# A change to a kernel

A Trainium2 kernel in Tile. Each change is traced through the code before it is run; then its result is given, and at the end why.

## The inputs

From the reference program:

~~~python
D_MODEL = 1024
BATCH = 1
SEQ = 512
DEPTH = 2
HEAD_DIM = 64
FOX_HEADS = 8
NSA_HEADS = 8
NSA_KV_HEADS = 2
NSA_GROUP = NSA_HEADS // NSA_KV_HEADS
CMP_BLOCK = 32
CMP_STRIDE = 16
CMP_HIDDEN = 4 * HEAD_DIM
SEL_BLOCK = 64
SEL_TOPK = 16
WINDOW = 512
Q_BLOCK = 128
ROPE_THETA = 500000.0
ROPE_DIM = HEAD_DIM // 4
D_FF = 4 * D_MODEL
RMS_EPS = 1e-6
FORGET_BIAS_INIT = 3.0
FORCE_SCORE = 1e6
NEG_BIG = -1e30
FOX_W = FOX_HEADS * HEAD_DIM
NSA_W = NSA_HEADS * HEAD_DIM
KV_W = NSA_KV_HEADS * HEAD_DIM
SPLITS = (FOX_W, FOX_W, FOX_W, FOX_HEADS, NSA_W, 6 * KV_W, 3 * NSA_HEADS, D_MODEL, D_MODEL)
D_IN = sum(SPLITS)
kernel_name = 'hybrid_fox_nsa_block'
_drawn_inputs = setup_inputs
def setup_inputs(seed: int = 0) -> dict:
    key = jax.random.key(seed)
    ks = jax.random.split(key, 17)
    f32 = jnp.float32
    nrm = lambda k, shape, fan_in: jax.random.normal(k, shape, f32) * fan_in ** -0.5
    return {
        'x': jax.random.normal(ks[0], (BATCH, SEQ, D_MODEL), f32),
        'norm_mix': 1.0 + 0.02 * jax.random.normal(ks[1], (DEPTH, D_MODEL), f32),
        'w_in': nrm(ks[2], (DEPTH, D_MODEL, D_IN), D_MODEL),
        'b_forget': FORGET_BIAS_INIT + 0.1 * jax.random.normal(ks[3], (DEPTH, FOX_HEADS), f32),
        'cmp_pos': 0.02 * jax.random.normal(ks[4], (DEPTH, 2, CMP_BLOCK, HEAD_DIM), f32),
        'cmp_w1': nrm(ks[5], (DEPTH, 2, CMP_BLOCK * HEAD_DIM, CMP_HIDDEN), CMP_BLOCK * HEAD_DIM),
        'cmp_b1': 0.02 * jax.random.normal(ks[6], (DEPTH, 2, CMP_HIDDEN), f32),
        'cmp_w2': nrm(ks[7], (DEPTH, 2, CMP_HIDDEN, HEAD_DIM), CMP_HIDDEN),
        'cmp_b2': 0.02 * jax.random.normal(ks[8], (DEPTH, 2, HEAD_DIM), f32),
        'w_o_fox': nrm(ks[9], (DEPTH, FOX_W, D_MODEL), FOX_W),
        'w_o_nsa': nrm(ks[10], (DEPTH, NSA_W, D_MODEL), NSA_W),
        'w_out': nrm(ks[11], (DEPTH, D_MODEL, D_MODEL), D_MODEL),
        'norm_mlp': 1.0 + 0.02 * jax.random.normal(ks[12], (DEPTH, D_MODEL), f32),
        'w_up': nrm(ks[13], (DEPTH, D_MODEL, D_FF), D_MODEL),
        'w_down': 0.5 * nrm(ks[14], (DEPTH, D_FF, D_MODEL), D_FF),
        'norm_final': 1.0 + 0.02 * jax.random.normal(ks[15], (D_MODEL,), f32),
    }
def setup_inputs(seed=0):
    import zlib
    import numpy as np
    out = dict(_drawn_inputs(seed))
    spreads = {}
    factors = {'norm_mix': 6.233,
     'b_forget': 3.511,
     'cmp_pos': 8.0,
     'cmp_b1': 8.0,
     'cmp_b2': 7.141,
     'norm_mlp': 3.565,
     'norm_final': 2.855}
    for name, (base, spread) in spreads.items():
        noise = np.random.default_rng([zlib.crc32(name.encode()), seed]).standard_normal(out[name].shape)
        drawn = base * np.exp(spread * noise) if base else spread * noise
        out[name] = __import__('jax').numpy.asarray(drawn.astype(out[name].dtype))
    for name, factor in factors.items():
        out[name] = (out[name] * factor).astype(out[name].dtype)
    return out
~~~

## The kernel

This version passes the check below. Parts that the changes do not touch are left out, as marked.

~~~python
from collections import deque
from contextlib import ExitStack
import numpy as np
import concourse.bacc as bacc
import concourse.bass as bass
import concourse.tile as tile
from concourse import mybir
# ... lines 8 to 13 stand in the diff
L = 2
D = 1024
T = 512
KT = D // 128
NB = T // 128
HD = 64
NEG = -1e30
BIG = 3.0e38
SWAP = [8, 9, 10, 11, 12, 13, 14, 15, 0, 1, 2, 3, 4, 5, 6, 7] + list(range(16, 32))
C_QA, C_KA, C_VA, C_F, C_QB = 0, 512, 1024, 1536, 1544
C_KC, C_VC, C_KS, C_VS, C_KW, C_VW = (2056 + 128 * i for i in range(6))
C_G, C_GA, C_GB = 2824, 2848, 3872
COLS = dict(b1=4, b2k=1, pos_k=16, pos_v=16, w2k=256, w2v=128, bf=8, b2v=64)
OFF, N_SMALL = {}, 0
for _n, _w in COLS.items():
    OFF[_n] = N_SMALL
    N_SMALL += _w
CONST = dict(ident=128, mask=512, cmask=128, rowv=4, ccmp=32, scmp=32)
COFF, N_CONST = {}, 0
for _n, _w in CONST.items():
    COFF[_n] = N_CONST
    N_CONST += _w
def rope_tables(pos):
    inv = np.float32(500000.0) ** (-np.arange(8, dtype=np.float32) / np.float32(8))
    ang = pos.astype(np.float32)[:, None] * inv.astype(np.float32)[None, :]
    cos, sin = np.cos(ang).astype(np.float32), np.sin(ang).astype(np.float32)
    c = np.ones((HD, len(pos)), np.float32)
    s = np.zeros((HD, len(pos)), np.float32)
    c[:8], c[8:16] = cos.T, cos.T
    s[:8], s[8:16] = -sin.T, sin.T
    return np.concatenate([c, c]), np.concatenate([s, s])
def constants():
    t = {}
    p = np.arange(128)
    t["ident"] = np.eye(128, dtype=np.float32)
    m = np.zeros((128, T), np.float32)
    m[:, 384:] = np.where(p[None, :] > p[:, None], NEG, 0.0)
    t["mask"] = m
    q = np.arange(NB)[None, :] * 128 + p[:, None]
    end = np.arange(32) * 16 + 31
    ok = (end[None, None, :] <= q[:, :, None]) & (np.arange(32) < 31)[None, None, :]
    t["cmask"] = np.where(ok, 0.0, NEG).astype(np.float32).reshape(128, 128)
    t["rowv"] = (q >= 31).astype(np.float32)
    cc, cs = rope_tables(np.arange(32) * 16 + 31)
    t["ccmp"], t["scmp"] = cc, cs
    return t
def col_blocks(w):
    k, m = w.shape
    return np.ascontiguousarray(w.reshape(k // 128, 128, m // 128, 128).transpose(2, 1, 0, 3))
def row_chunks(w):
    return np.ascontiguousarray(w.reshape(4, 2, 128, w.shape[1]).transpose(0, 2, 1, 3))
def layout(a):
    d = {}
    d["xT"] = np.ascontiguousarray(a["x"].reshape(T, D).T.reshape(KT, 128, T))
    wb, wva, wg2, wo, wout, wup, wt, w1, small = ([] for _ in range(9))
    for l in range(L):
        w = a["w_in"][l]
        order = []
        for p in range(4):
            order += [C_KA + 128 * p, C_QA + 128 * p]
        order += [C_KC, C_VC, C_KS, C_KW] + [C_QB + 128 * p for p in range(4)]
        order += [C_GA + 128 * m for m in range(8)] + [C_GB + 128 * m for m in range(8)]
        cols = np.concatenate([np.arange(c, c + 128) for c in order])
        wb.append(col_blocks(w[:, cols]))
        wva.append(row_chunks(w[:, C_VA:C_VA + 512]))
        g2 = np.concatenate([w[:, C_VS:C_VS + 128], w[:, C_VW:C_VW + 128],
                             w[:, C_F:C_F + 8], w[:, C_G:C_G + 24]], axis=1)
        wg2.append(row_chunks(g2))
        both = []
        for name in ("w_o_fox", "w_o_nsa"):
            b = col_blocks(a[name][l])
            both.append(b.reshape(4, 2, 128, 4 * 128).transpose(0, 2, 1, 3))
        wo.append(np.stack(both))
        wout.append(col_blocks(a["w_out"][l]))
        wup.append(col_blocks(a["w_up"][l]))
        wd = a["w_down"][l]
        e = wd.reshape(4, 2, 2, 2, 128, 2, 512)
        wt.append(np.stack([e[:, :, :, k, :, d].transpose(0, 1, 3, 2, 4).reshape(4, 2, 128, 1024)
                            for k, d in ((0, 0), (0, 1), (1, 1), (1, 0))], 1))
        w1.append(a["cmp_w1"][l].reshape(2, 8, 2, 128, 256).transpose(0, 1, 3, 2, 4))
# ... lines 94 to 103 left out
        small.append(np.concatenate([s[n] for n in COLS], axis=1))
# ... lines 105 to 115 left out
def run(*gens):
    for g in gens:
        for _ in g:
            pass
class Body:
    def __init__(self, ctx, tc, nc, a):
        self.tc, self.nc, self.a = tc, nc, a
        P = lambda name, bufs, **kw: ctx.enter_context(tc.tile_pool(name=name, bufs=bufs, **kw))
        self.cp = P("cp", 1)
        self.sb = P("sb", 1)
        self.sm = P("sm", 1)
        self.ps = P("ps", 2, space=bass.MemoryType.PSUM)
        self.dp = P("dp", 1, space=bass.MemoryType.DRAM)
    BUFS = dict(raw=2, wh=2, wl=2, uh=8, ul=8, oh=8, ol=8, va=4, kd=2, q2=3, vn=1, e=2, t2=13, tmp=3,
                hl=1, r=1, crs=2, sx=4, small=1, cc=1, s4=8, e0=2, big=1, kcz=1, g4=2)
    MOVED = ("hl", "kd", "q2")
    def t(self, tag, shape, dt=F32, name=None):
        pool = self.sm if tag in self.MOVED else self.sb
        return pool.tile(shape, dt, name=name or tag, tag=tag, bufs=self.BUFS[tag])
    def p(self, tag):
        return self.ps.tile([128, 512], F32, name="ps_" + tag, tag=tag, bufs=2)
    def fetch(self):
        if self.plan and self.plan[0] is not None:
            src, n = self.plan.popleft()
            tag = self.raws.popleft() if self.raws else "raw"
            raw = self.t(tag, [128, 1024], name="raw")
            self.nc.sync.dma_start(raw[:, :n], src)
            self.loaded.append((raw, src, n))
    def convert(self):
# ... lines 145 to 149 left out
        raw, src, n = self.loaded.popleft()
# ... lines 151 to 155 left out
        nc.scalar.copy(h[:, :n], raw[:, :n])
        nc.vector.tensor_tensor(lo[:, :n], raw[:, :n], h[:, :n].bitcast(F32), op=OP.subtract)
        self.split.append((h, lo, src, n))
        self.fetch()
    def weights(self, src, n=1024):
        if not self.split:
            self.convert()
        h, lo, s, m = self.split.popleft()
        assert str(s) == str(src) and m == n, (s, src, n)
# ... lines 165 to 170 left out
    def gemm(self, ps, w, k0, xs, ks=8, start=True, stop=True):
        h, lo = w
        mm = self.nc.tensor.matmul
        for i in range(ks):
            xh, xl = xs[i]
            c = slice((k0 + i) * 128, (k0 + i + 1) * 128)
# ... lines 177 to 184 left out
    def block(self, src, xs, done, tag="mm"):
        w = self.weights(src)
        ps = self.p(tag)
        yield from self.gemm(ps, w, 0, xs)
        done(ps)
    def make_u(self, x, g, k):
        nc = self.nc
        h = self.t("uh", [128, T], F32R)
        lo = self.t("ul", [128, T], F32R)
        nc.scalar.activation(h, x, AF.Copy, scale=g[:, k:k + 1])
        nc.vector.scalar_tensor_tensor(lo, x, g[:, k:k + 1], h.bitcast(F32), op0=OP.mult, op1=OP.subtract)
# ... lines 196 to 215 left out
    def table(self, f, after):
        self.nc.scalar.activation(self.t("s4", [128, 1], name="warm"), after[:, :1], f)
    def rstd(self, acc, tags=("O", "O"), wait=iter(()), exp=True, copy=True):
        nc = self.nc
        n = acc[0].shape[-1] // 128
        ps = self.p(tags[0])
        for b in range(n):
            for i, t in enumerate(acc):
                nc.tensor.matmul(ps[:, 2 * b:2 * b + 2], t[:, b * 128:(b + 1) * 128],
                                 self.ones2, start=i == 0, stop=i == len(acc) - 1)
        v, s, y, z = (self.t("s4", [128, NB], name=k)[:, :n] for k in "vsyz")
        nc.vector.tensor_scalar(v, ps[:, 0:2 * n:2], 1.0 / D, 1e-6, op0=OP.mult, op1=OP.add)
        nc.scalar.activation(s, v, AF.Sqrt)
        if exp:
            self.table(AF.Exp, s)
        nc.vector.reciprocal(y, s)
        nc.vector.tensor_mul(z, y, y)
        nc.vector.scalar_tensor_tensor(z, z, -0.5, v, op0=OP.mult, op1=OP.mult)
        rc = self.t("g4", [128, NB], name="rcol")[:, :n]
# ... lines 235 to 237 left out
        ps = self.p(tags[1])[:, :128 * n]
        for b in range(n):
            nc.tensor.matmul(ps[:, b * 128:(b + 1) * 128], rc[:, b:b + 1].to_broadcast([128, 128]), self.ident,
                             start=True, stop=True)
        if not copy:
            return ps, rc
        R = self.t("r", [128, T], name="R")[:, :128 * n]
        nc.scalar.copy(R, ps)
        return R, rc
    CHUNKS = ((0, 1, 2, 3), (2, 3, 0, 1))
    def token_proj(self, srcs, n, banks, u, chunks):
        mm = self.nc.tensor.matmul
        for c in chunks:
            first = len(srcs[c]) == 2
            parts = []
            for j in range(2):
                if len(u) <= 2 * c + j:
                    self.first_u(u, 2 * c + j)
                if first:
                    h, lo = self.weights(srcs[c][j], n)
                    parts.append((h[:, :n], lo[:, :n]))
            if not first:
                h, lo = self.weights(srcs[c][0], 2 * n)
                if len(srcs[0]) == 2 and c == 1:
                    self.setup()
                parts = [(h[:, j * n:(j + 1) * n], lo[:, j * n:(j + 1) * n]) for j in range(2)]
            for j in range(2):
                uh, ul = u[2 * c + j]
                h, lo = parts[j]
                first, last = c == chunks[0] and j == 0, c == chunks[-1] and j == 1
                for b in range(NB):
                    s = slice(b * 128, (b + 1) * 128)
                    mm(banks[b][:, :n], uh[:, s], h, start=first, stop=False)
                    mm(banks[b][:, :n], uh[:, s], lo, start=False, stop=False)
                    mm(banks[b][:, :n], ul[:, s], h, start=False, stop=last)
                if j == 0:
                    self.ahead()
                yield
    def roped(self, ps):
        nc = self.nc
        sh = self.t("tmp", [128, T])
        nc.vector.stream_shuffle(sh, ps, SWAP)
        o = self.t("tmp", [128, T])
        nc.vector.tensor_mul(o, ps, self.CRS[:, 0])
        nc.vector.tensor_tensor(sh, sh, self.CRS[:, 1], op=OP.mult)
        nc.vector.tensor_tensor(o, o, sh, op=OP.add)
        return o
    def scaled(self, ps):
        o = self.t("tmp", [128, T])
        self.nc.vector.tensor_mul(o, ps, self.R)
        return o
    def hilo(self, x, scale, hl=None):
        nc = self.nc
        if hl is None:
            h, lo = (self.t("sx", [128, T], F32R, name="qs") for _ in range(2))
        else:
            h, lo = hl[:, 0], hl[:, 1]
        nc.scalar.activation(h, x, AF.Copy, scale=scale)
        nc.vector.scalar_tensor_tensor(lo, x, scale, h.bitcast(F32), op0=OP.mult, op1=OP.subtract)
        return h, lo
    def k_pair(self, x, fox=None, branch=None):
        hl = self.t("hl", [128, 2, T], F32R)
        self.hilo(x, 1.0, hl)
        if branch == 1:
            for e in range(2):
                for f in range(2):
                    self.nc.gpsimd.dma_start(self.kk[f * 64:(f + 1) * 64, :, e, 1].bitcast(F32),
                                             hl[e * 64:(e + 1) * 64, :, :128].bitcast(F32))
        kd = self.t("kd", [128, 2, 2, T], F32R)
        for e in range(2):
            for f in range(2):
                (self.nc.gpsimd if branch == 1 else self.nc.sync).dma_start(
                    kd[f * 64:(f + 1) * 64, e].bitcast(F32), hl[e * 64:(e + 1) * 64].bitcast(F32))
            if fox is not None:
                h = 2 * fox + e
                for f in range(2):
                    self.nc.sync.dma_start(kd[64 + f:65 + f, e, 1].rearrange("p (b t) -> p b t", b=NB).bitcast(F32),
                                           self.CC[32 * f + h:32 * f + h + 25:8].bitcast(F32))
        if branch == 0:
            for e in range(2):
                self.nc.gpsimd.tensor_copy(self.kk[:, :, e, 0], kd[:, e, :, :128].bitcast(F32))
        return kd
    def q_pair(self, x, fox=False):
        hl = self.hilo(x, 0.125, self.t("hl", [128, 2, T], F32R) if fox else None)
        q2 = self.t("q2", [128, 2, T], F32R)
        for e in range(2):
            for f in range(2):
                self.nc.sync.dma_start(q2[f * 64:(f + 1) * 64, e].bitcast(F32),
                                         hl[f][e * 64:(e + 1) * 64].bitcast(F32))
        if not fox:
            self.qs.append(hl)
            return q2
        qx = []
        for e in range(2):
            t = self.t(("oh", "ol")[e], [128, T], F32R, name="qx")
            self.nc.gpsimd.memset(t[64:128].bitcast(F32), 0.0)
            self.nc.gpsimd.memset(t[64:66].bitcast(F32), 1.0)
# ... lines 335 to 355 stand in the diff
            qs = q[:, i * 128:(i + 1) * 128]
            keys = k[:, :, :w]
            nc.tensor.matmul(ps[:, :w], qs, keys[:, 0], start=True, stop=False)
# ... lines 359 to 394 stand in the diff
        if u.get("first", True):
            u["O"][0] = self.p("O")
        O = u["O"][0]
# ... lines 398 to 404 stand in the diff
                nc.tensor.matmul(O[:, T - n:], v, pt[g][f][:, o:o + n],
                                 start=first and b == 0 and f == 0, stop=last and b == 3 and f == 1)
            yield
        if "after" in u:
            u["after"]()
    def out_half(self, O, o, e):
        nc = self.nc
        t = self.t("tmp", [128, T])
        s, f = slice(64 * e, 64 * e + 64), slice(64 * (1 - e), 64 * (1 - e) + 64)
        nc.scalar.copy(t[s], O[f])
        nc.vector.tensor_add(o[s], O[s], t[s])
    def out_pair(self, o):
        nc = self.nc
        h = self.t("oh", [128, T], F32R)
        lo = self.t("ol", [128, T], F32R)
        nc.scalar.copy(h, o)
        nc.vector.tensor_sub(lo, o, h.bitcast(F32))
        return h, lo
    def attend(self, units, fill, rate, lead):
        n = len(units)
        owed = 0.0
        for _ in range(lead):
            next(fill)
        for t in range(n + 2):
            gens = []
            if t < n:
                while not units[t]["ready"]():
                    next(fill)
                gens.append(self.scores(units[t]))
            if 1 <= t <= n:
                gens.append(self.transposes(units[t - 1]))
            if t >= 2:
                gens.append(self.values(units[t - 2]))
            while gens:
                for g in list(gens):
                    try:
                        next(g)
                    except StopIteration:
                        gens.remove(g)
                owed += rate
                while owed >= 1.0:
                    owed -= 1.0
                    next(fill, None)
        run(fill)
    def softmax_part(self, e, ps, sums):
        nc = self.nc
        mx = self.t("s4", [128, 1], name="mx")
        with self.tc.high_priority(20):
            nc.vector.tensor_tensor_reduce(e, ps, self.mask[:, T - e.shape[-1]:], -1.0, BIG, OP.add, OP.min, mx)
            nc.scalar.activation(e, e, AF.Exp, bias=mx, scale=-1.0, accum_out=sums)
    def pair_rows(self, P):
        A = P["kind"] == 0
        if A:
            E = [self.t("e", [128, 1280], name="E") for _ in range(2)]
            return [[E[e][:, 64 * i * (i + 1):64 * (i + 1) * (i + 2)] for i in range(NB)] for e in range(2)]
        one, two, three = (self.t("t2", [128, T], name="E") for _ in range(3))
        both = self.t("hl", [128, 2, T], name="E")
        return [[P["first"][0], one[:, :256], two[:, :384], three],
                [P["first"][1], one[:, 256:], both[:, 0, :384], both[:, 1]]]
    def pair_scores(self, P):
        nc = self.nc
        mate = P.get("mate")
        if "sums" not in P:
            P["sums"] = self.t("s4", [128, 8], name="sm")
        if mate is not None:
            mate["sums"] = self.t("s4", [128, 8], name="sm")
            mate["first"] = [None, None]
        r = self.t("s4", [128, 8], name="rr").rearrange("p (e i) -> p e i", e=2)
        sums = P["sums"].rearrange("p (e i) -> p e i", e=2)
        E = P["E"] = self.pair_rows(P)
        for i in range(NB):
            n = 128 * (i + 1)
            for e in range(2):
                if i == 0 and mate is None:
                    continue
                q = P["q"](e)[:, i * 128:(i + 1) * 128]
                keys = P["kk"]() if i == 0 else P["k"]()[:, :, :n]
                ps = self.p("S")
                w = max(n, 256)
                for f in range(2):
                    nc.tensor.matmul(ps[:, :w], q, keys[:, f], start=f == 0, stop=f == 1)
                self.softmax_part(E[e][i], ps[:, :n], P["sums"][:, 4 * e + i:4 * e + i + 1])
                if i == 0:
                    mate["first"][e] = self.t("e0", [128, 128])
                    self.softmax_part(mate["first"][e], ps[:, 128:256], mate["sums"][:, 4 * e:4 * e + 1])
                if i % 2 == 0 or e == 0:
                    yield
            if i % 2 == 1:
                two = slice(i - 1, i + 1)
                nc.vector.reciprocal(r[:, :, two], sums[:, :, two])
                nc.vector.tensor_mul(r[:, :, two], r[:, :, two], P["gate"](two))
                for j in (i - 1, i):
                    for e in range(2):
                        x, f = E[e][j], r[:, e, j:j + 1]
                        if j:
                            nc.vector.tensor_scalar(x, x, f, None, op0=OP.mult)
                        else:
                            nc.scalar.activation(x, x, AF.Copy, scale=f)
                yield
    GROUPS = tuple(tuple((e, i, b) for e, i, b in g) for g in (
        ((0, 0, 0), (0, 1, 0), (1, 0, 0), (1, 1, 0)), ((0, 2, 0), (0, 3, 0), (1, 2, 0), (1, 3, 0)),
        ((0, 1, 1), (1, 1, 1), (0, 3, 3), (1, 3, 3)), ((0, 2, 1), (0, 3, 1), (1, 2, 1), (1, 3, 1)),
        ((0, 2, 2), (0, 3, 2), (1, 2, 2), (1, 3, 2))))
    def pair_transposes(self, P):
        nc = self.nc
        E = P["E"]
        P["pt"] = []
        for g in self.GROUPS:
            ps = self.p("PT")
            for j, (e, i, b) in enumerate(g):
                nc.tensor.transpose(ps[:, j * 128:(j + 1) * 128], E[e][i][:, b * 128:(b + 1) * 128], self.ident)
            h = self.t("t2", [128, T], F32R, name="pth")
            lo = self.t("t2", [128, T], F32R, name="ptl")
            nc.scalar.copy(h, ps)
            nc.vector.tensor_sub(lo, ps, h.bitcast(F32))
            P["pt"].append((h, lo))
            yield
    def pair_values(self, P):
        O = P["O"]
        first = P["kind"] == 0
        def product(o, b, hl, new=False):
            for f, x in enumerate(hl):
                self.nc.tensor.matmul(o, P["v"](b), x, start=new and f == 0, stop=not first and f == 1,
# ... lines 528 to 532 left out
        product(X, 0, P["pt"][0], first)
        yield
        product(Y, 0, P["pt"][1], first)
        yield
        for w, (o, b) in enumerate(((X, 1), (Y, 3))):
            product(parts(o)[:, :, 128:], b, [x[:, 256 * w:256 * w + 256].rearrange("p (e q) -> p e q", e=2)
                                              for x in P["pt"][2]])
            if w == 0 and not first:
                P["after"](0)
        yield
        product(Y, 1, P["pt"][3])
        yield
        product(Y, 2, P["pt"][4])
        if not first:
            P["after"](1)
    def attend_pairs(self, pairs, fill, rate, lead):
# ... lines 549 to 552 left out
        for t in range(n + 1):
            plan = []
            if t < n:
                while not pairs[t]["ready"]():
                    next(fill)
                plan.append((self.pair_scores(pairs[t]), (2, 2, 2, 2) if pairs[t]["kind"] == 0 else (1, 2, 1, 2)))
            if t:
                plan.append((self.pair_transposes(pairs[t - 1]), (1, 2, 2, 0)))
                plan.append((self.pair_values(pairs[t - 1]), (0, 1, 2, 2)))
# ... lines 562 to 574 left out
    def compress(self, kc, vc, small, l):
        nc, a = self.nc, self.a
        A = []
        for x, pos in ((kc, "pos_k"), (vc, "pos_v")):
            t = [self.t("t2", [128, 8, 2, 32], name="ca") for _ in range(2)]
            v = x.rearrange("p (n j r) -> p r j n", j=8, r=2)
            for half in range(2):
# ... lines 582 to 584 left out
                for h in range(2):
                    for r in range(2):
                        copy = nc.scalar.copy if r else nc.vector.tensor_copy
                        copy(t[half][r * 64:(r + 1) * 64, :, h, :31], v[h * 64:(h + 1) * 64, r, :, half:half + 31])
                yield
            A.append(t)
        hp = self.p("O")
        loaded = deque()
        def load(c):
            for i in range(2 if c < 8 else 0):
                raw = self.t(("oh", "ol")[i], [128, T], name="w1")
                nc.sync.dma_start(raw, a["w1"][l, i, c].rearrange("p j m -> p (j m)"))
                loaded.append(raw)
        load(0)
        load(1)
        for c in range(0, 8, 2):
# ... lines 601 to 611 left out
            with self.tc.high_priority(60):
# ... lines 613 to 619 left out
        nc.scalar.copy(h, hp[:, :256])
        pt = self.p("S")
        for c in range(2):
            nc.tensor.transpose(pt[:, c * 128:(c + 1) * 128], h[:, c * 128:(c + 1) * 128], self.ident)
        bias = self.t("s4", [128, 4], name="bias")
        nc.vector.tensor_add(bias, pt[:, 31:256:64], small[:, OFF["b1"]:OFF["b1"] + 4])
        g = self.t("tmp", [128, 4, 64], name="g")
        nc.vector.tensor_add(g, pt[:, :256].rearrange("p (c n) -> p c n", c=4),
                             bias[:, :, None].to_broadcast([128, 4, 64]))
# ... lines 629 to 632 left out
        nc.scalar.activation(x3, x3, AF.Tanh, scale=float(np.sqrt(2.0 / np.pi)))
# ... lines 634 to 642 left out
        ps = self.p("S")
# ... lines 644 to 652 left out
        nc.scalar.activation(k, ps[:, :64], AF.Identity, bias=small[:, OFF["b2k"]:OFF["b2k"] + 1], scale=0.5)
# ... lines 654 to 660 left out
        for e in range(2):
            s, c = slice(64 * e, 64 * e + 64), slice(64 + 32 * e, 96 + 32 * e)
            nc.scalar.copy(self.kcz[s, :, 0, c], k2[s])
# ... lines 664 to 668 left out
        for k in range(4):
            s = slice(32 * k, 32 * k + 32)
            z = self.vz[s, :, k % 2]
            nc.scalar.copy(z[:, :, :64], v[s])
            nc.gpsimd.tensor_sub(z[:, :, 64:], v[s], z[:, :, :64].bitcast(F32))
    def cmp_probs(self, hk):
# ... lines 675 to 683 left out
        nc.scalar.copy(s, sc)
        pt = self.p("PT")
        for b in range(NB):
            sl = slice(b * 128, (b + 1) * 128)
            nc.tensor.transpose(pt[:, sl], s[:, sl], self.ident)
        x = self.t("tmp", [128, T])
        cm = self.const("cmask").rearrange("p (b n) -> p b n", b=NB)[:, :, None, :].to_broadcast([128, NB, 4, 32])
        nc.vector.tensor_add(x.rearrange("p (b r n) -> p b r n", b=NB, r=4),
                             pt.rearrange("p (b r n) -> p b r n", b=NB, r=4), cm)
# ... lines 693 to 698 left out
        nc.scalar.activation(x, x, AF.Exp)
# ... lines 700 to 703 left out
        nc.vector.reciprocal(z, z)
        gt = self.gates[:, :, 0, 4 * hk:4 * hk + 4]
        nc.vector.tensor_mul(z.rearrange("p (b r) -> p b r", b=NB), z.rearrange("p (b r) -> p b r", b=NB), gt)
        nc.vector.tensor_mul(x3, x3, z[:, :, None].to_broadcast([128, 16, 32]))
        yield
        pt = self.p("PT")
        for b in range(NB):
            sl = slice(b * 128, (b + 1) * 128)
            nc.tensor.transpose(pt[:, sl], x[:, sl], self.ident)
        self.pc[hk] = []
        for f in range(2):
            c = self.t("t2", [128, T], F32R, name="cp")
            s, o = (slice(64 * e, 64 * e + 64) for e in (f, 1 - f))
            nc.scalar.copy(c[s], pt[s])
            nc.vector.tensor_sub(c[o], pt[s], c[s].bitcast(F32))
            self.pc[hk].append(c)
# ... lines 720 to 723 left out
    def setup(self):
# ... lines 725 to 728 left out
        self.ident = self.const("ident")
        self.mask = self.const("mask")
# ... lines 731 to 735 left out
    def forget(self, z):
# ... lines 737 to 740 left out
        p, before = wide[:, 0, :32], wide[:, 1, :32]
        nc.vector.scalar_tensor_tensor(e, z, -1.0, z, op0=OP.mult, op1=OP.min)
        nc.scalar.activation(e, e, AF.Exp)
        nc.vector.tensor_scalar(s, e, 2.0, None, op0=OP.add)
        nc.vector.reciprocal(s, s)
# ... lines 746 to 752 left out
        nc.vector.scalar_tensor_tensor(p, p, 2.0, m, op0=OP.mult, op1=OP.subtract)
        tri = self.t("tmp", [128, 128], name="tri")
        nc.vector.scalar_tensor_tensor(tri, self.mask[:, 384:], 1.0 / NEG, self.ident, op0=OP.mult, op1=OP.add)
# ... lines 756 to 758 left out
        ps = self.p("S")[:, :128]
        nc.tensor.matmul(ps, wide[:, 1], self.ones2[:, :1].to_broadcast([128, 128]), start=True, stop=False)
        nc.tensor.matmul(ps, wide[:, 0], tri, start=False, stop=True)
        nc.scalar.copy(self.CC[0:32], ps[:32])
# ... lines 763 to 766 left out
    def turn_tag(self):
        self.turn += 1
        return ("mm", "S", "PT", "O")[self.turn % 4]
# ... lines 770 to 791 left out
        yield from ((wo[1][m], 1024) for m in range(4))
        yield from ((flat(a["wout"][l, m]), 1024) for m in self.OUT)
        yield None
    def layer(self, l, u):
        nc, a = self.nc, self.a
        wb = a["wb"][l].rearrange("m p k c -> m p (k c)")
        va = [self.p(t) for t in ("PT", "S", "PT", "O" if l else "S")]
        src = [[a["wva"][l, c].rearrange("p j m -> p (j m)")] for c in range(4)]
        if l == 0:
            src[0] = [a["wva"][l, 0][:, j] for j in range(2)]
        g = self.token_proj(src, 512, va, u, self.CHUNKS[l])
# ... lines 803 to 815 left out
        for b in range(NB):
            v = self.t("va", [128, 8, 128], F32R, name="vf")
            pv = va[b].rearrange("p (h d) -> p h d", h=8)
            nc.scalar.activation(v[:, :, :64], pv, AF.Copy, scale=rc[:, b:b + 1])
            nc.vector.scalar_tensor_tensor(v[:, :, 64:], pv, rc[:, b:b + 1], v[:, :, :64].bitcast(F32),
                                           op0=OP.mult, op1=OP.subtract)
            VF.append(v)
        run(g)
        VN = self.t("vn", [128, NB, 4, 128], F32R)
        z = self.t("z", [128, NB, 8])
        th = self.t("th", [128, NB, 24])
        rch = self.t("s4", [128, NB], name="rch")
        nc.vector.tensor_scalar(rch, rc, 0.5, None, op0=OP.mult)
        for b in range(NB):
# ... lines 830 to 833 left out
            nc.scalar.activation(th[:, b], g2[b][:, 264:288], AF.Tanh, scale=rch[:, b:b + 1])
            nc.scalar.activation(VN[:, b, :, :64], pv, AF.Copy, scale=r)
            nc.vector.scalar_tensor_tensor(VN[:, b, :, 64:], pv, r, VN[:, b, :, :64].bitcast(F32),
                                           op0=OP.mult, op1=OP.subtract)
        self.gates = gt = self.t("gates", [128, NB, 3, 8])
        nc.vector.tensor_scalar(gt, th.rearrange("p b (h c) -> p b c h", c=3), 0.5, 0.5, op0=OP.mult, op1=OP.add)
        for b in range(NB):
# ... lines 841 to 881 left out
        run(fox_proj(0, ("PT", "PT")))
# ... lines 883 to 885 left out
        def nsa_pairs(p):
            hk, f = divmod(p, 2)
            O = []
            def after(side):
                ps, q = O[side], slice(256 * side, 256 * side + 256)
# ... lines 891 to 897 left out
                for e in range(2):
                    s, x, c = slice(64 * e, 64 * e + 64), slice(64 * (1 - e), 64 * (1 - e) + 64), slice(256 * e, 256 * e + 256)
                    nc.scalar.copy(t[s], ps[x, c])
# ... lines 901 to 916 left out
        def gate_tanh(ps, tag="tmp"):
            s = self.t(tag, [128, T], name="gate")
            nc.vector.tensor_mul(s, ps, R)
            nc.scalar.activation(s, s, AF.Tanh, scale=0.5)
# ... lines 921 to 941 left out
        def mix():
# ... lines 943 to 945 left out
            nc.scalar.activation(h, y, AF.Copy, scale=0.5)
            nc.vector.scalar_tensor_tensor(lo, y, 0.5, h.bitcast(F32), op0=OP.mult, op1=OP.subtract)
            mixed.append((h, lo))
# ... lines 949 to 959 left out
        x = [self.t("t2", [128, T], name="x") for _ in range(KT)]
# ... lines 961 to 964 left out
    def mlp(self, l, x, mixed, gm):
        nc, a = self.nc, self.a
        S = Pairs(self, l, x, gm)
# ... lines 968 to 976 left out
        for j, m in enumerate(self.OUT):
            ps = self.bank()
            w = self.weights(a["wout"][l, m].rearrange("p k c -> p (k c)"))
            for i, _ in enumerate(self.gemm(ps, w, 0, mixed)):
# ... lines 981 to 986 left out
            if j % 2 == 0:
                work.append(self.first(pairs[j // 2], 3))
            else:
                work.append(pairs[j // 2])
# ... lines 991 to 997 left out
        for c in range(4):
# ... lines 999 to 1001 left out
            S.down(self.handover if l + 1 < L and c == 3 else None)
# ... lines 1003 to 1010 left out
        todo = deque(order)
        def reload():
            m = todo.popleft()
            xn[m] = self.t("t2", [128, T], name="x")
            nc.gpsimd.dma_start(xn[m], self.xr[m])
        def rest(m):
            lo = self.t("ul", [128, T], F32R)
            nc.vector.scalar_tensor_tensor(lo, xn[m], self.gain[:, 16 * l + 16 + m:16 * l + 17 + m],
                                           u_next[m][0].bitcast(F32), op0=OP.mult, op1=OP.subtract)
            u_next[m].append(lo)
        for _ in range(5):
            reload()
        for i, m in enumerate(order):
            ps = self.p(("PT", "S", "PT", "O", "mm", "O", "mm", "S")[i])
            for t in range(NB):
                nc.tensor.matmul(ps[:, t * 128:(t + 1) * 128], S.o[t][m // 4][:, m % 4 * 128:(m % 4 + 1) * 128],
                                 self.ident, is_transpose=True, start=t == 0, stop=t == NB - 1, skip_group_check=True)
            nc.vector.tensor_add(xn[m], xn[m], ps)
            upper = self.t("uh", [128, T], F32R)
            nc.scalar.activation(upper, xn[m], AF.Copy, scale=self.gain[:, 16 * l + 16 + m:16 * l + 17 + m])
# ... lines 1031 to 1064 left out
    def first_u(self, u, k):
        x = self.t("t2", [128, T], name="x")
        self.nc.sync.dma_start(x, self.a["xT"][k])
        u.append(self.make_u(x, self.gain[:, :8], k))
        self.acc = self.sumsq(x, self.acc, k == KT - 1, True)
    def go(self):
# ... lines 1071 to 1077 left out
        ps = self.p("PT")
        for _ in range(self.WARM):
            nc.tensor.matmul(ps[:, :128], ones, ones, start=True, stop=True)
        warm = self.t("s4", [128, 1], name="warm")
        nc.scalar.activation(warm, ones[:, :1], AF.Exp)
# ... lines 1083 to 1091 left out
class Pairs:
# ... lines 1093 to 1095 left out
    def __init__(self, body, l, x, gm):
        self.b, self.nc, self.l, self.x, self.gm = body, body.nc, l, x, gm
        self.raw, self.ops, self.src = {}, {}, []
# ... lines 1099 to 1103 left out
        self.o = [[None, None] for _ in range(NB)]
        wup = body.a["wup"][l]
        flat = lambda m: wup[m].rearrange("p k c -> p (k c)")
        for c in range(4):
            self.downs[len(self.src) + 4] = Down(c)
            for g in range(4 * c, 4 * c + 4):
                self.src.append((flat(2 * g + 1), flat(2 * g)))
            self.src += [None, None]
    def prepare(self):
# ... lines 1113 to 1124 left out
        def scaled(i):
            t = b.t("t2", [128, T], name="bs")
            A.activation(t, self.x[i], AF.Copy, scale=self.gm[:, i:i + 1])
            return t[:, :256], t[:, 256:]
        def pair(p):
            b11, b12 = scaled(p)
            A.copy(h11[:, p], b11)
            yield
            t12, t34 = (b.t("t2", [128, 2, 256], name="ts") for _ in range(2))
            V.tensor_tensor(t12[:, 0], b12, b11, op=OP.subtract)
            V.tensor_tensor(l11[:, p], b11, f(h11[:, p]), op=OP.subtract)
            A.copy(t12h[:, 0, p], t12[:, 0])
            yield
            V.tensor_tensor(t12l[:, 0, p], t12[:, 0], f(t12h[:, 0, p]), op=OP.subtract)
            yield
            b21, b22 = scaled(p + 4)
            A.copy(h21[:, p], b21)
            yield
            V.tensor_tensor(t12[:, 1], b22, t12[:, 0], op=OP.subtract)
            A.copy(t12h[:, 1, p], t12[:, 1])
            V.tensor_tensor(l21[:, p], b21, f(h21[:, p]), op=OP.subtract)
            yield
            V.tensor_tensor(t12l[:, 1, p], t12[:, 1], f(t12h[:, 1, p]), op=OP.subtract)
            V.tensor_tensor(t34[:, 0], b12, b22, op=OP.subtract)
            A.activation(h22[:, p], b22, AF.Copy, scale=-1.0)
            yield
            V.tensor_tensor(t34[:, 1], b21, t12[:, 1], op=OP.subtract)
            A.copy(t34h[:, :, p], t34)
            yield
            V.tensor_tensor(t3l[:, p], t34[:, 0], f(t34h[:, 0, p]), op=OP.subtract)
            V.scalar_tensor_tensor(l22[:, p], b22, -1.0, f(h22[:, p]), op0=OP.mult, op1=OP.subtract)
            yield
            V.tensor_tensor(t4l[:, p], t34[:, 1], f(t34h[:, 1, p]), op=OP.subtract)
# ... lines 1158 to 1166 left out
    def norm(self, acc):
        b, nc = self.b, self.nc
        V, A = nc.vector, nc.scalar
        v, s, y, z = (b.t("s4", [128, NB], name=k) for k in "vsyz")
        rc = b.t("g4", [128, NB], name="rcol")
        self.rc2 = b.t("g4", [128, 2 * NB], name="rc2")
        def sums():
            ps = b.p("PT")
            for t in range(NB):
                nc.tensor.matmul(ps[:, 2 * t:2 * t + 2], acc[0][:, t * 128:(t + 1) * 128], b.ones2, start=True, stop=True)
            self.mean = ps[:, 0:2 * NB:2]
# ... lines 1178 to 1180 left out
        def first():
            V.reciprocal(y, s)
            V.tensor_mul(z, y, y)
            V.scalar_tensor_tensor(z, z, -0.5, v, op0=OP.mult, op1=OP.mult)
        def second():
            V.scalar_tensor_tensor(rc, z, 1.5, y, op0=OP.add, op1=OP.mult)
            V.tensor_mul(self.rc2[:, :NB], rc, rc)
            V.tensor_scalar(self.rc2[:, NB:], self.rc2[:, :NB], -1.0, None, op0=OP.mult)
# ... lines 1189 to 1192 left out
    def combos(self, d, p):
# ... lines 1194 to 1199 left out
        b11, b12, b21, b22 = (c[:, i, s] for i in range(2) for s in (slice(0, 256), slice(256, T)))
        q = b.t(("wh", "wl")[p % 2], [128, 4, 256], F32R, name="k_q")
        z = pair("t2")
        h13, h24 = pair("oh"), pair("oh")
        l13, l24 = pair("ol"), pair("ol")
        for i, hl in enumerate(((q[:, 0], q[:, 2]), (h13[:, 0], l13[:, 0]), (h24[:, 0], l24[:, 0]),
# ... lines 1206 to 1208 left out
        sub = lambda o, x, y: V.tensor_tensor(o, x, y, op=OP.subtract)
# ... lines 1210 to 1215 left out
        return dict(t13=t13_, t24=t24_,
                    hq=lambda: A.copy(q[:, :2], c[:, :, :256]),
                    h13=lambda: A.copy(h13, t13), h24=lambda: A.copy(h24, t24),
                    hz=lambda: A.activation(z[:, 0], b22, AF.Copy, scale=-1.0),
                    ql=lambda: sub(q[:, 2:], c[:, :, :256], f(q[:, :2])),
                    l13=lambda: sub(l13, t13, f(h13)), l24=lambda: sub(l24, t24, f(h24)),
                    lz=lambda: V.scalar_tensor_tensor(z[:, 1], b22, -1.0, f(z[:, 0]), op0=OP.mult, op1=OP.subtract))
    def side(self, k, name):
        job = self.jobs.get(k, {}).pop(name, None)
# ... lines 1225 to 1230 left out
    def unit_at(self, k):
        return k < len(self.src) and self.src[k] is not None
    def down_at(self, k):
        return self.downs.get(k)
    def load(self, k):
        if k >= len(self.src):
# ... lines 1237 to 1239 left out
        if self.src[k] is not None:
            self.raw[k] = []
            for r in self.src[k]:
                t = b.t(tag, [128, 1024], name="raw")
                self.nc.sync.dma_start(t, r)
                self.raw[k].append(t)
# ... lines 1246 to 1248 left out
        for i in range(2):
            t = b.t(tag, [128, 1024], name="raw")
            self.nc.sync.dma_start(t, self.rows(d, 0 if first else 1, i))
            (d.tops if first else d.mids).append(t)
# ... lines 1253 to 1257 left out
    def sum(self, k, i):
        if self.unit_at(k):
            a11, _, a21, a22 = self.blocks(k)
            s = self.sums.setdefault(k, {})
            o = s[i] = self.b.t("sx", [128, 512])
# ... lines 1263 to 1267 left out
    def source(self, k, i):
        a11, a12, _, a22 = self.blocks(k)
        s = self.sums.get(k, {})
        return (a11, s.get(1), s.get(2), a22, a11, a12, s.get(2))[i]
    def cast(self, k, i):
# ... lines 1273 to 1275 left out
        elif self.unit_at(k) and i not in ops:
            h, lo = self.entry()
            self.nc.scalar.copy(h, self.source(k, i))
# ... lines 1279 to 1281 left out
    def rest(self, k, i):
        if self.down_at(k):
            self.remain(self.down_at(k))
        elif self.unit_at(k) and (k, i) not in self.rested:
            self.rested.add((k, i))
            h, lo = self.ops[k][i]
            self.nc.vector.tensor_tensor(lo, self.source(k, i), h.bitcast(F32), op=OP.subtract)
# ... lines 1289 to 1309 left out
    def product(self, ps, k, i, xs, new):
        h, lo = self.ops[k][i]
# ... lines 1312 to 1314 left out
        for p in range(n):
            c = slice(p * 128, (p + 1) * 128)
# ... lines 1317 to 1320 left out
    def up(self, job, *args):
# ... lines 1322 to 1326 left out
        cast, rest, after = self.cast, self.rest, self.after
# ... lines 1328 to 1330 left out
        def product(ps, i, new=False):
# ... lines 1332 to 1342 left out
        A.activation(q, a, AF.Copy, scale=-1.0)
# ... lines 1344 to 1360 left out
        A.activation(y, q, AF.Copy, scale=-1.0)
# ... lines 1362 to 1369 left out
        A.copy(z, d)
# ... lines 1371 to 1376 left out
        A.copy(r, q)
# ... lines 1378 to 1382 left out
        V.tensor_tensor(c[:, 1, 256:], y, d, op=OP.subtract)
# ... lines 1384 to 1395 left out
    def stream(self, d):
        i, p = [(i, p) for i in (3, 5) for p in range(4)][d.streamed]
        d.streamed += 1
        t = d.streams[i, p] = self.b.t("sx", [128, 512])
# ... lines 1400 to 1404 left out
    def part(self, d):
        i, p = self.ORDER[len(d.entries)]
        h, lo = self.entry()
        self.nc.scalar.copy(h, self.operand(d, i, p))
        d.entries.append((h, lo))
    def remain(self, d):
        i, p = self.ORDER[d.remained]
        h, lo = d.entries[d.remained]
        d.remained += 1
        self.nc.vector.tensor_tensor(lo, self.operand(d, i, p), h.bitcast(F32), op=OP.subtract)
    def matrix(self, d, j, ps, new, only=(0, 1), cols=slice(0, 512)):
        i, p = self.ORDER[j]
        wh, wl = (w[:, cols] for w in d.entries[j])
        xh, xl = d.xs[i][p]
        for t in only:
            s = slice(t * 128, t * 128 + 128)
            for f, (a, m) in enumerate(((xh, wh), (xh, wl), (xl, wh))):
                self.nc.tensor.matmul(ps[t][:, cols], a[:, s], m, start=new and f == 0, stop=f == 2,
                                      skip_group_check=True)
    def into(self, ps, row, side, sign, cols=slice(0, 512)):
        s = self.staged.pop((row, side), None)
        k = row + (NB if sign < 0 else 0)
        if self.o[row][side] is None:
            o = self.o[row][side] = self.b.t("t2", [128, T], name="o")
            if s is None:
                self.nc.vector.tensor_scalar(o, ps, self.rc2[:, k:k + 1], None, op0=OP.mult)
                return
        o = self.o[row][side][:, cols]
        self.nc.vector.scalar_tensor_tensor(o, ps[:, cols], self.rc2[:, k:k + 1], o if s is None else s,
                                            op0=OP.mult, op1=OP.add)
    def turn(self, half, side):
        b, nc = self.b, self.nc
        ps = [b.p("PT"), b.p("O")]
        for t in range(2):
            tok = slice(half * 256 + t * 128, half * 256 + t * 128 + 128)
            for j in range(4):
                nc.tensor.matmul(ps[t][:, j * 128:(j + 1) * 128], self.x[4 * side + j][:, tok], b.ident,
                                 is_transpose=True, start=j == 0, stop=j == 3, skip_group_check=True)
        self.turned = ps, half, side
    def settle(self):
        ps, half, side = self.turned
        tile = self.b.t("crs", [128, 2, T], name="xt") if half == 0 else None
        for t in range(2):
            row = 2 * half + t
            if half == 0:
                o = self.staged[row, side] = tile[:, t]
            else:
                o = self.o[row][side] = self.b.t("t2", [128, T], name="o")
            self.nc.scalar.copy(o, ps[t])
# ... lines 1454 to 1456 left out
    TAGS = (("mm", "S"), ("PT", "O"), ("mm", "S"), ("PT", "O"))
# ... lines 1458 to 1461 left out
    def down(self, more=None):
# ... lines 1463 to 1512 left out
        for j in range(22 if last else len(order)):
# ... lines 1514 to 1518 left out
            t = turns.get(j)
# ... lines 1520 to 1535 left out
    def finish(self, d, bank, evac):
# ... lines 1537 to 1540 left out
        one, two, three, base, mean, s, r, q, rc, more = (few[:, 16 * i:16 * i + 4] for i in range(10))
        first, second = slice(0, 256), slice(256, 512)
        def square(t, side, sums, cols=slice(0, 512)):
            o = b.t("tmp", [128, T], name="sq")[:, cols]
            A.activation(o, self.o[t][side][:, cols], AF.Square, accum_out=sums[:, t:t + 1])
# ... lines 1546 to 1549 left out
        def root(sums, below, ts):
            A.activation(s[:, ts], sums[:, ts], AF.Sqrt, bias=below[:, ts], scale=1.0 / D)
        def factor(ts):
            V.reciprocal(r[:, ts], s[:, ts])
# ... lines 1554 to 1556 left out
        def factor1(t):
            ts = slice(t, t + 1)
            V.reciprocal(r[:, ts], s[:, ts])
# ... lines 1560 to 1563 left out
        def scale(engine, t, side):
            x, f = self.o[t][side], rc[:, t:t + 1]
            if engine is A:
                A.activation(x, x, AF.Copy, scale=f)
            else:
                V.scalar_tensor_tensor(x, x, f, gain[:, 512 * side:512 * side + 512], op0=OP.mult, op1=OP.mult)
        def products(js, ps, t, cols=slice(0, 512), new=False):
# ... lines 1571 to 1574 left out
        A.activation(gain, gain, AF.Copy, scale=-0.5)
        while d.remained < 28:
            self.remain(d)
        P = bank(5)[0]
# ... lines 1579 to 1583 left out
        self.matrix(d, 22, P, False)
        self.matrix(d, 23, P, False)
        evac("Aa")
        square(0, 0, two)
# ... lines 1588 to 1591 left out
        square(1, 0, two)
        self.into(D2[1], 3, 0, -1, second)
        weigh(V, 1, 1)
        both, row2, row3 = slice(0, 2), slice(2, 3), slice(3, 4)
        add(mean, two, base, both)
        A.activation(s[:, both], mean[:, both], AF.Sqrt)
        evac("D2a")
        square(2, 0, two)
        root(two, base, row2)
        factor(both)
        scale(V, 0, 0)
        store(0, 0)
        scale(A, 0, 1)
# ... lines 1605 to 1608 left out
        square(3, 0, two, first)
        add(mean, two, base, row2)
        factor1(2)
        add(more, two, base, row3)
# ... lines 1613 to 1615 left out
        scale(V, 1, 0)
        store(1, 0)
        scale(A, 1, 1)
# ... lines 1619 to 1621 left out
        scale(A, 3, 1)
        store(3, 1, A)
        scale(V, 3, 0)
        store(3, 0)
        scale(A, 2, 1)
        store(2, 1, A)
        scale(V, 2, 0)
# ... lines 1629 to 1635 left out
def chain(*gens):
    for g in gens:
# ... lines 1638 to 1644 left out
    live = [a, b]
# ... lines 1646 to 1653 left out
def build(arrays):
# ... lines 1655 to 1657 left out
    a["y"] = nc.dram_tensor("y", (NB, 128, D), F32, kind="ExternalOutput").ap()
# ... lines 1659 to 1666 left out
~~~

## The check

Each version is built for the chip and then run in the instruction-level simulator with its race detector on. The run must end, and the outputs must be finite and agree with the reference within bounds. A version can fail by a data race, a semaphore race, a deadlock, NaN or inf, wrong values, a read of memory that it has not written, or a refusal by the build. The simulator fills memory that was never written with NaN and refuses most reads of bytes that still belong to an earlier tile. Tile gives a tile its slot at its first write; tiles of one tag take their slots in the order in which the code first writes them, while other ready work may be reordered; a deadlock over slots is found when the kernel is built.

## Change 1, to the kernel above

~~~diff
--- before.py
+++ after.py
@@ -8,6 +8,7 @@
 from concourse.bass_utils import run_bass_kernel_spmd
 F32 = mybir.dt.float32
 F32R = mybir.dt.float32r
+F16 = mybir.dt.float16
 AF = mybir.ActivationFunctionType
 OP = mybir.AluOpType
 AX = mybir.AxisListType
@@ -335,21 +336,15 @@
             self.nc.sync.dma_start(t[:64].bitcast(F32), hl[0][e * 64:(e + 1) * 64].bitcast(F32))
             qx.append(t)
         return q2, qx
+    UP = 2.0 ** 15
     def scores(self, u):
         nc = self.nc
         q, k = u["q"](), u["k"]()
-        E = self.t("e", [128, 1280], name="E")
-        sm = u.get("sm")
-        if sm is None:
-            sm = self.t("s4", [128, NB], name="sm")
-        u["E"] = u.get("E", [])
-        def probs(e, ps, sm, i):
-            n = 128 * (i + 1)
-            mx = self.t("s4", [128, 1], name="mx")
-            with self.tc.high_priority(20):
-                nc.vector.tensor_tensor_reduce(e, ps, self.mask[:, T - n:], -1.0, BIG, OP.add, OP.min, mx)
-                nc.scalar.activation(e, e, AF.Exp, bias=mx, scale=-1.0, accum_out=sm[:, i:i + 1])
-        for i in range(len(u["E"]), NB):
+        P = u["P"] = self.t("e", [128, 20, 128], F16, name="P")
+        sm = self.t("s4", [128, NB], name="sm")
+        r = self.t("s4", [128, NB], name="rr")
+        E = []
+        for i in range(NB):
             n = 128 * (i + 1)
             w = max(n, 256)
             ps = self.p("S")
@@ -359,36 +354,44 @@
             if "qx" in u:
                 qs = u["qx"]()[:, i * 128:(i + 1) * 128]
             nc.tensor.matmul(ps[:, :w], qs, keys[:, 1], start=False, stop=True)
-            e = E[:, 64 * i * (i + 1):64 * (i + 1) * (i + 2)]
-            probs(e, ps[:, :n], sm, i)
-            u["E"].append(e)
-            yield
-        r = self.t("s4", [128, NB], name="rr")
-        nc.vector.reciprocal(r, sm)
-        for i in range(NB):
-            e = u["E"][i]
-            if i > 0:
-                nc.vector.tensor_scalar(e, e, r[:, i:i + 1], None, op0=OP.mult)
-            else:
-                nc.scalar.activation(e, e, AF.Copy, scale=r[:, i:i + 1])
+            e = self.t("sx", [128, T], name="E")[:, :n]
+            self.softmax_part(e, ps[:, :n], sm[:, i:i + 1])
+            E.append(e)
+            if i % 2:
+                yield
+                two = slice(i - 1, i + 1)
+                nc.vector.reciprocal(r[:, two], sm[:, two])
+                nc.vector.tensor_scalar(r[:, two], r[:, two], self.UP, None, op0=OP.mult)
+                for j in (i - 1, i):
+                    h, lo = (self.row(P, j)[:, :, f] for f in range(2))
+                    e = E[j].rearrange("p (b k) -> p b k", k=128)
+                    nc.scalar.activation(h, e, AF.Copy, scale=r[:, j:j + 1])
+                    nc.vector.scalar_tensor_tensor(lo, e, r[:, j:j + 1], h, op0=OP.mult, op1=OP.subtract)
+                    self.turned(u, j)
+            yield
+    def row(self, P, i):
+        o = 6 * i - 6 if i else 4
+        return P[:, o:o + 2 * i + 2].rearrange("p (b f) k -> p b f k", f=2)
+    def turned(self, u, i):
+        if i == 0:
+            u["PT"] = self.t("e", [128, 20, 128], F16, name="PT")
+        o = 6 * i - 6 if i else 4
+        s = slice(o, o + 2 * i + 2)
+        self.nc.sync.dma_start(u["PT"][:, s], u["P"][:, s].rearrange("p g k -> p (g k)"), transpose=True)
     def transposes(self, u):
-        nc = self.nc
-        E = u["E"]
+        nc, PT, down = self.nc, u["PT"], 1.0 / self.UP
         u["pt"] = []
-        for g in range(3):
-            ps = self.p("PT")
-            if g < 2:
-                todo = [(i, g) for i in range(g, NB)]
-            else:
-                todo = [(3, 3), (2, 2), (3, 2)]
-            for j, (i, b) in enumerate(todo):
-                nc.tensor.transpose(ps[:, j * 128:(j + 1) * 128], E[i][:, b * 128:(b + 1) * 128], self.ident)
-            n = 128 * len(todo)
-            h = self.t("t2", [128, T], F32R, name="pth")
-            lo = self.t("t2", [128, T], F32R, name="ptl")
-            nc.scalar.copy(h[:, :n], ps[:, :n])
-            nc.vector.tensor_sub(lo[:, :n], ps[:, :n], h[:, :n].bitcast(F32))
-            u["pt"].append((h, lo))
+        for o, n in ((0, 3), (2, 3), (10, 2)):
+            h, lo = (self.t("t2", [128, 4, 128], F32R, name=k) for k in ("pth", "ptl"))
+            c = slice(1, 4) if o == 0 else slice(0, n)
+            src = [PT[:, o + f:o + f + 6 * n - 5:6] for f in range(2)]
+            nc.scalar.activation(h[:, c], src[0], AF.Copy, scale=down)
+            nc.vector.tensor_scalar(lo[:, c], src[1], down, None, op0=OP.mult)
+            if n == 3:
+                b, k = (0, 4) if o == 0 else (3, 18)
+                for f, t in enumerate((h, lo)):
+                    nc.gpsimd.tensor_scalar(t[:, b], PT[:, k + f], down, None, op0=OP.mult)
+            u["pt"].append([t.rearrange("p b q -> p (b q)") for t in (h, lo)])
             yield
     def values(self, u):
         nc = self.nc
@@ -398,7 +401,7 @@
         first = u.get("first", True)
         pt = u["pt"]
         last = u.get("last", True)
-        todo = [(0, 0, 0, 512), (1, 1, 0, 384), (2, 2, 128, 256), (3, 2, 0, 128)]
+        todo = [(0, 0, 0, 512), (1, 1, 0, 384), (2, 2, 0, 256), (3, 1, 384, 128)]
         for b, g, o, n in todo:
             v = u["v"](b)
             for f in range(2):
~~~

### Trace

1. The hunks, in order.
- `F16` is defined.
- `scores`: `P` becomes an fp16 `[128, 20, 128]` tile under tag `e`. The rows `E` move to tag `sx`. `r` is scaled by `UP`, and the hi and lo parts go into `P`.
- `row` and `turned` are new. `PT` is a second tile under tag `e`, filled by transposing DMAs on the sync queue.
- `transposes`: the PE transposes and PSUM tag `PT` go. ScalarE, VectorE and GpSimd copy from SBUF `PT` into `t2` tiles.
- `values`: new offsets in `todo`.

2. Layout of `P`. With `o = 6 * i - 6 if i else 4` and length `2 * i + 2`, row 0 holds groups 4..5, row 1 holds 0..3, row 2 holds 6..11 and row 3 holds 12..19. The rows are disjoint and cover 0..19. Inside a row, the group is o + 2b + f. Every group of `P` is written before `turned` reads it, and `turned` writes the same slice of `PT`.

3. Readers in `transposes`, with `src = PT[:, o+f : o+f+6n-5 : 6]`.
- o=0, n=3: the slice 0:13:6 gives groups 0, 6, 12, which are rows 1, 2, 3 at block 0, placed in columns 1..3. GpSimd puts group 4+f (row 0, block 0) in column 0.
- o=2: groups 2, 8, 14 are block 1 of rows 1..3, placed in columns 0..2. Group 18+f = 12 + 2·3 + f is row 3, block 3, placed in column 3.
- o=10, n=2: the slice 10:17:6 gives groups 10 and 16, which are block 2 of rows 2 and 3, placed in columns 0..1. The highest stop is 18, inside 20.

4. `values`. Block 0 reads `pt[0][:, 0:512]`, and block 1 reads `pt[1][:, 0:384]` into `O[:, 128:]`. Block 2 reads `pt[2][:, 0:256]` into `O[:, 256:]`, and block 3 reads `pt[1][:, 384:512]` into `O[:, 384:]`. Each range matches step 3. Columns 256..511 of `pt[2]` stay unwritten and unread.

5. Range and precision. A normalised probability is at most 1, so h is at most 32768, below the fp16 maximum of 65504. The pair h and lo carries about 22 bits for large values, with an absolute floor near 2^-39 after `down`. No inf arises, and the values hold.

6. Operands. The Trainium skill, "DMA: Bandwidth & Descriptors", requires a hardware queue, an SBUF destination, a 2-byte dtype, partitions in multiples of 16 and 32-byte alignment. The sync queue, fp16, 128 partitions and 256-byte groups meet these conditions. All transposes come from one stream, so its warning about two streams does not apply. How the builder maps a `[128, g·128]` source onto a `[128, g, 128]` destination is something the Trainium skill does not say. GpSimd reads and writes SBUF only. Tag `e` was 1280 × 4 = 5120 bytes, and 20 × 128 × 2 = 5120 bytes, so nothing grows.

7. Removed waits. The old `E` was released by the PE transposes. Now `P` is released by its four DMAs, and `PT` is released by all three groups of `transposes`. Each unit takes two tiles of tag `e`, with `e=2`.

8. Could tag `e` cycle? `attend` runs `scores(t)`, `transposes(t-1)` and `values(t-2)` round-robin.
- Round 1: scores i=0 and transposes group 0.
- Round 2: scores i=1 up to the inner `yield`, and group 1.
- Round 3: the first write of `P(t)`, then `turned` allocates `PT(t)`, and only then is group 2 of unit t-1 issued.

The first writes come in the order P0, PT0, P1, PT1. P(t) needs the slot of P(t-1), whose readers are DMAs of the previous step. PT(t) needs PT(t-1) released, so it waits on group 2 of t-1, which is traced later. That group reads PT(t-1), which is complete, and writes two `t2` tiles. It needs nothing from PT(t), and Tile may place ready work ahead of the waiting DMA. The cycle closes only if those `t2` slots are unavailable.

9. Tag `t2`, 13 slots. At group 2 of t-1, unit t-1 holds 6 tiles. `values(t-2)` has issued blocks 0 and 1 and holds up to 6. The total of 12 fits, and block 0 frees `pt[0]` without needing PT(t). The new `todo` keeps `pt[1]` until block 3, which is issued in round 4 and depends only on older tiles and on `O`. The fill generators may also hold `t2` tiles, as `compress` does, but the fill order is left out. On the printed lines no cycle forms here.

10. Tag `sx`, 4 slots. This is a new user of the tag. `scores` takes one tile per i, and tiles i-1 and i are freed together by the scaling after the inner `yield`. So two must be live at once, across a yield at which `next(fill)` runs. Who else holds `sx`? `hilo` with `hl is None` takes two `sx` tiles named `qs`. In `q_pair`, this happens when `fox` is false, and then:
`self.qs.append(hl)`
The pair is kept for a later reader and is not freed by the four DMAs into `q2`.

11. When does that happen? The block order in `layout` is the four K/Q pairs of FoX, then `C_KC, C_VC, C_KS, C_KW`, then four `C_QB` blocks. Only `run(fox_proj(0, ...))` is printed before the attention, and `attend` waits on `units[t]["ready"]()` while it advances `fill`. So the later projections run as fill between the FoX score steps. Eight FoX units give 10 steps of fill, and the `C_QB` blocks follow in the stream.

The kept pairs serve `cmp_probs(hk)`, which reads `self.gates[:, :, 0, 4*hk:4*hk+4]`: four heads, or two q pairs. Two pairs of two tiles make 4 tiles, exactly `sx=4`. The constant fits a tag that `qs` fills completely before `cmp_probs` reads it. The reading lines, 675 to 683, and the fill order, 841 to 881, are left out.

12. Following it through. After one NSA `q_pair` inside `attend`, 2 slots are held and `scores` has exactly the 2 it needs. The second `q_pair` takes the other 2 once E(i-1) and E(i) are scaled. The next `e = self.t("sx", ...)` is first written after those `qs` tiles, in code order, and finds no free slot until `cmp_probs` reads `qs`. That reader is traced later. Its matmuls and `self.p("PT")` tiles follow in code order, and its `tmp` tiles and PSUM tag `S` are shared with the stalled units. The score banks under `S`, with `bufs=2`, stay held by scores whose `softmax_part` cannot write `e`, and `compress`, on which `cmp_probs` depends, takes `self.p("S")` too. A later first write under `S` or `tmp` queues behind these tiles, which closes a cycle over slots.

13. Name check. `Body.turned` is a method, while `self.turned = ps, half, side` is set on `Pairs`, a different object. The two do not collide.

14. Weighing. Indices, coverage and range close in steps 2 to 5, and tags `e` and `t2` close in steps 8 and 9. The open fault is tag `sx`: the printed `self.qs.append(hl)` keeps tiles of a 4-slot tag alive while `scores` now needs two of them at a time. It bites if the NSA q projections overlap the FoX units, which the weight order suggests. A refusal of the multi-block transposing DMA is possible and would come earlier, but no printed line shows it. The forecast is a deadlock over slots, found at the build.

Verdict before the run: it deadlocks (chance of passing: 35 in 100).

### Result

The version deadlocked.

~~~text
DeadlockException: Deadlock detected!
Tile ps_S_1763 (needed by I-1764, InstMatmult from kernel.py::353) is waiting for a slot of tag 'S' of pool 'ps' (bufs=2); all of that tag's slots are held by ps_S_1722, ps_S_1747.
Tile qs_1714 (needed by I-1716, InstTensorScalarPtr from kernel.py::297) is waiting for a slot of tag 'sx' of pool 'sb' (bufs=4); all of that tag's slots are held by E_1701, qs_1643, qs_1644, qs_1713.
Tile kd_1567 (needed by I-1568, InstDMACopy from kernel.py::310) is waiting for a slot of tag 'kd' (without tag= or offset=, a tile's tag is its name) of pool 'sm' (bufs=2); all of that tag's slots are held by kd_1242, kd_1497.
Tile ps_mm_2127 (needed by I-2128, InstMatmult from kernel.py::178) is waiting for a slot of tag 'mm' of pool 'ps' (bufs=2); all of that tag's slots are held by ps_mm_1950, ps_mm_2049.
Tile wh_2188 (needed by I-2190, InstTensorCopy from kernel.py::157) is waiting for a slot of tag 'wh' (without tag= or offset=, a tile's tag is its name) of pool 'sb' (bufs=2); all of that tag's slots are held by wh_2056, wh_2134.
Tile raw_2308 (needed by I-2309, InstDMACopy from kernel.py::143) is waiting for a slot of tag 'raw' (without tag= or offset=, a tile's tag is its name) of pool 'sb' (bufs=2); all of that tag's slots are held by raw_2138, raw_2192.
If the tiles on a line above must be live at the same time, raise bufs= for their tag or give some of them another tag.
  line 1667, in kernel: nc = build(arrays)
  line 1662, in build: with tile.TileContext(nc) as tc, ExitStack() as ctx:
~~~

## Trying a fix

Steps 10 to 12 found it. Tag `sx` (bufs=4) is held by E_1701, qs_1643, qs_1644 and qs_1713 while qs_1714 waits, so the partner row of E_1701 cannot enter. The `S` line follows from that. The rows must leave `sx` without adding memory.

~~~diff
--- before.py
+++ after.py
@@ -344,4 +344,5 @@
         sm = self.t("s4", [128, NB], name="sm")
         r = self.t("s4", [128, NB], name="rr")
+        rows = self.t("e", [128, 1280], name="E")
         E = []
         for i in range(NB):
@@ -355,5 +356,5 @@
                 qs = u["qx"]()[:, i * 128:(i + 1) * 128]
             nc.tensor.matmul(ps[:, :w], qs, keys[:, 1], start=False, stop=True)
-            e = self.t("sx", [128, T], name="E")[:, :n]
+            e = rows[:, 64 * i * (i + 1):64 * (i + 1) * (i + 2)]
             self.softmax_part(e, ps[:, :n], sm[:, i:i + 1])
             E.append(e)
@@ -368,6 +369,7 @@
                     nc.scalar.activation(h, e, AF.Copy, scale=r[:, j:j + 1])
                     nc.vector.scalar_tensor_tensor(lo, e, r[:, j:j + 1], h, op0=OP.mult, op1=OP.subtract)
-                    self.turned(u, j)
-            yield
+            yield
+        for i in range(NB):
+            self.turned(u, i)
     def row(self, P, i):
         o = 6 * i - 6 if i else 4
~~~

`sx` belongs to `qs` again. Tag `e` now gets its first writes as E, P, PT per unit. PT takes the slot of E once row 3 is split, the next E that of P, the next P that of PT, so two slots of 5120 bytes suffice. P waits for group 2 of the previous unit, with no fill step between. Left over are the values from the multi-block transposing DMA and the t2 tiles of the fill generators. Chance of passing: 60 in 100.

The patched version passed the check.

The run confirms that the shortage under `sx` is gone and that tag `e` holds E, P and PT in two slots; it was not run on a chip. The patch cures the fault. It gives up issuing a pair's transposing DMAs before the later rows are scored: all four now follow row 3. "The rows must leave `sx` without adding memory" is too strong: no run tried a larger `bufs=` or showed that memory is short.

## Why change 1 failed

The rule comes from the message: tiles of one tag that must be live at the same time cannot outnumber `bufs`. First writes keep code order, so a row whose even partner already holds a slot can queue behind a kept tile. Before the change, the rows of a unit were slices of one `e` tile, which got its slot at the write of the first row; no later row needed a slot of its own, and none competed with the kept `qs` tiles.

On a chip. The build stops while the instructions are being ordered, so no program exists and nothing reaches a chip.

The trace in hindsight. Step 10 decided it: rows need two `sx` slots while `self.qs.append(hl)` keeps others. Step 12 had the order wrong. It said the second `q_pair` "takes the other 2 once E(i-1) and E(i) are scaled"; the message shows that it took one slot, `qs_1713`, beside `E_1701`, and `qs_1714` stalled. Steps 9, 11 and 12 rested on left-out lines: the fill order and the reader of `qs`. The message bears out the overlap of step 11: `qs` tiles are live beside a FoX row, and in the printed code only the non-FoX `q_pair` makes them. It names `S` among the waits but no `tmp`, which step 12 offered as a link of the cycle. Step 14 closed tags `e` and `t2`. The patched version passes with the `t2` use of `transposes` unchanged, but it has a third tile per unit under `e` and a later PT, so it does not test step 8 as written. It keeps the multi-block transposing DMA, which settles the doubt of step 6 for the build and the simulator only.

To carry over. When a change moves short-lived tiles onto an existing tag, count the tiles of that tag that other code keeps alive, as with `self.qs.append(hl)`. Add those that interleaved generators can allocate between two tiles that are freed together, add those two tiles themselves, and compare the sum with `bufs`.
